# A change to a kernel

A Trainium2 kernel in raw Bass. Each change is traced through the code before it is run; then its result is given, and at the end why.

## The inputs

From the reference program:

~~~python
D_MODEL = 1024
BATCH = 1
SEQ = 256
DEPTH = 2
CTX_LEN = 256
GRID_W = 64
N_MIXERS = 4
Q_BLOCK = 128
ROPE_THETA = 10000.0
NORM_EPS = 1e-6
N_MOD = 9
D_FF = 2816
NEG_INF = -1e30
DA_QK_DIM = 64
DA_HEADS = D_MODEL // (2 * DA_QK_DIM)
DA_V_DIM = 2 * DA_QK_DIM
DA_QKV = 2 * DA_HEADS * 2 * DA_QK_DIM + DA_HEADS * DA_V_DIM
GA_HEAD_DIM = 128
GA_HEADS = D_MODEL // GA_HEAD_DIM
GA_KV_HEADS = 2
MLA_HEADS = 16
MLA_Q_RANK = 256
MLA_KV_RANK = 128
MLA_NOPE_DIM = 64
MLA_ROPE_DIM = 32
MLA_V_DIM = 64
SWA_HEAD_DIM = 64
SWA_HEADS = D_MODEL // SWA_HEAD_DIM
SWA_KV_HEADS = 2
WINDOW = 128
BAND = Q_BLOCK + 2 * WINDOW
ROPE_THETA_2 = 500000.0
ROPE_DIM = 16
DSA_HEADS = 8
DSA_HEAD_DIM = 64
DSA_NOPE_DIM = DSA_HEAD_DIM - ROPE_DIM
DSA_KV_RANK = 128
DSA_V_DIM = 64
IDX_HEADS = 4
IDX_DIM = 64
INDEX_TOPK = 256
SB_HEADS = 8
SB_HEAD_DIM = 64
ML_HEADS = 4
ML_HEAD_DIM = 128
ML_CHUNK = 64
ML_CONV = 4
N_BRANCHES = 3
BRANCH_WIDTH = 512
DSA_Q_WIDTH = DSA_HEADS * DSA_HEAD_DIM
def setup_inputs(seed=0):
    out = dict(first_inputs(seed))
    for name, value in second_inputs(seed + 1).items():
        if name != "x":
            out[name + "_2"] = value
    return out
def setup_inputs(seed=0):
    import zlib
    import numpy as np
    out = dict(_drawn_inputs(seed))
    spreads = {}
    factors = {'da_subln': 4.095,
     'ga_q_norm': 8.0,
     'ga_k_norm': 8.0,
     'dsa_kv_norm_w_2': 8.0,
     'ml_i_bias_2': 182.065,
     'ml_f_bias_2': 3.047,
     'ml_norm_w_2': 8.0,
     'norm_w_2': 4.714,
     'final_norm_w_2': 22.691}
    for name, (base, spread) in spreads.items():
        noise = np.random.default_rng([zlib.crc32(name.encode()), seed]).standard_normal(out[name].shape)
        drawn = base * np.exp(spread * noise) if base else spread * noise
        out[name] = __import__('jax').numpy.asarray(drawn.astype(out[name].dtype))
    for name, factor in factors.items():
        out[name] = (out[name] * factor).astype(out[name].dtype)
    return out
~~~

## The kernel

This version passes the check below. Parts that the changes do not touch are left out, as marked.

~~~python
from contextlib import ExitStack
import math
import numpy as np
import concourse.bass as bass
from concourse import mybir
F32 = mybir.dt.float32
F32R = mybir.dt.float32r
ACT = mybir.ActivationFunctionType
ALU = mybir.AluOpType
AX = mybir.AxisListType
P = 128
D = 1024
KC = D // P
S = 256
# ... lines 15 to 21 left out
DA_HEADS, DA_QK, DA_V = 8, 64, 128
# ... lines 23 to 75 left out
NTH_OF_KIND = [KINDS[:n + 1].count(k) for n, k in enumerate(KINDS)]
HALVES = len(HALF_SLOT)
COLS = dict(cond=KC * 2, ada_b=DEPTH * 72 * 2, norm_g=DEPTH * 6 * KC * 2, lam=4, subln=1, gaq=1,
            gak=1, norm2=DEPTH * KC, final=KC, kvn=DEPTH, mln=DEPTH * 4, conv=DEPTH * ML_TAPS * 8,
            gate_bias=DEPTH, eps=1, one=1)
COL_AT = {}
_n = 0
for _name, _w in COLS.items():
# ... lines 84 to 91 stand in the diff
    _n = 0
    for _name, _w in _tabs.items():
        TAB_AT[_name] = _n
        _n += _w
NTABS, NHTABS = sum(TABS.values()), sum(HTABS.values())
# ... lines 97 to 104 left out
ODD_ROWS = dict(idx_k=0, krope=64, ml_f=96, ml_i=100, idx_w=104)
# ... lines 106 to 108 left out
def program(nc, wk, x_in, cols_in, crow_in, tabs_in, htabs_in, trig_in, uk_in, uv_in, out):
    with ExitStack() as ctx:
        def sem(name):
            return ctx.enter_context(nc.semaphore(name))
# ... lines 113 to 129 left out
        trig = place("fixed", "trig", 2 * S)
# ... lines 131 to 147 left out
        mix = place("mixer", "mix", 30 * S)
# ... lines 149 to 160 left out
        kr = place("second", "kr", S)
        ik = place("second", "ik", S)
        iq = place("second", "iq", 2 * S)
# ... lines 164 to 168 left out
        dq = place("second", "dq", 4 * S)
# ... lines 170 to 182 left out
        tmp = place("second", "tmp", 2 * S)
# ... lines 184 to 200 left out
        ps = [ctx.enter_context(nc.psum_tensor(f"ps{i}", [P, 512], F32)) for i in range(8)]
        bankA, bankV, bankN, bankM = ps[0:2], ps[2:4], ps[4], ps[5]
# ... lines 203 to 223 left out
        a_free = sem("a_free")
        v_free = sem("v_free")
# ... lines 226 to 241 left out
        yr_ready = sem("yr_ready")
        y_copied = sem("y_copied")
        yc_copied = sem("yc_copied")
# ... lines 245 to 252 stand in the diff
        hn_ready = sem("hn_ready")
        s_full = sem("s_full")
        max_ready = sem("max_ready")
# ... lines 256 to 273 left out
        def tab(name, a=0, b=None):
            n = TAB_AT[name]
            if name in TABS:
                return tabs[:, n + a:n + (TABS[name] if b is None else b)]
            return htabs[:, n + a:n + (HTABS[name] if b is None else b)]
# ... lines 279 to 297 left out
        def tile(buf, k, a=0, n=S):
            return buf[:, k * S + a:k * S + a + n]
# ... lines 300 to 302 left out
        DA_V_AT, DA_PROB, DA_PT, DA_TMP = 0, 16 * S, 24 * S, 28 * S
        GA_Q, GA_K, GA_V_AT, GA_PROB, GA_PT, GA_TMP = 0, 8 * S, 12 * S, 16 * S, 20 * S, 24 * S
# ... lines 305 to 311 left out
        DA_BESIDE = 2 * (2 * DA_HEADS - 3)
        def da_tile(n):
            m = n // 2 + DA_HEADS * (n % 2)
            return qk[:, m * TT:(m + 1) * TT]
# ... lines 316 to 319 left out
        DA_UNITS = [(h, qt, 0 if qt < 2 else S) for h in range(DA_HEADS) for qt in range(4)]
# ... lines 321 to 323 left out
        def _(sp):
# ... lines 325 to 344 left out
            sp.dma_start(trig[:, :], trig_in[0]).then_inc(trig_ready, 16)
            load(FT + FT // 2 + ADA_BY[0] - FIRST_A + 16)
            sp.wait_ge(rope_ready, 16)
            sp.dma_start(trig[:, :], trig_in[1]).then_inc(trig_ready, 16)
# ... lines 349 to 352 left out
            sp.dma_start(trig[:, :], trig_in[2]).then_inc(trig_ready, 16)
# ... lines 354 to 367 left out
            sp.wait_ge(out_done, 32)
        @block.tensor
        def _(pe):
# ... lines 371 to 377 stand in the diff
                mm(bank, hi, x_lo, start=False, stop=False, skip_group_check=skip)
                return mm(bank, lo, x_hi, start=False, stop=last, skip_group_check=skip)
            def weights(h):
                pe.wait_ge(wlo_ready, h + 1)
            def keep_clock(bank, n):
                for _ in range(n):
                    mm(bank[:, 0:P], tab("ident"), tab("ident"), start=True, stop=True)
            def bank_a():
                nonlocal a
                if a >= 2:
                    pe.wait_ge(a_free, a - 1)
                a += 1
                return bankA[(a - 1) % 2]
            def bank_v():
                nonlocal v
                if v >= 2:
                    pe.wait_ge(v_free, v - 1)
                v += 1
                return bankV[(v - 1) % 2]
# ... lines 397 to 437 left out
                mm(bankN[:, 0:S], tab("ones"), tile(sq2, 0), start=True, stop=False)
                pe.wait_ge(sq_ready, sq_seen + ADDED + 1)
                mm(bankN[:, 0:S], tab("ones"), tile(sq2, ADDED), start=False, stop=False)
# ... lines 441 to 444 left out
                    last = mm(bankN[:, 0:S], tab("ones"), tile(sq2, c), start=False, stop=c == KC - 1)
# ... lines 446 to 542 left out
                    last = nc.tensor.transpose(bankM[:, to:to + 2], shift_row(s, t * P, P), tab("ident")[0:2, 0:2])
# ... lines 544 to 569 left out
            def ffn_out(T, sub):
# ... lines 571 to 577 left out
                for j in range(FT - NW):
                    weights(H + j)
                    pe.wait_ge(hlo_ready, hids + j + 1)
                    for m in range(KC):
                        if j == 0:
                            if OUT_BANK[m] == 4:
                                pe.wait_ge(rstd_ready, norms)
                            elif OUT_BANK[m] in (0, 1):
                                pe.wait_ge(a_free, a - 1 + OUT_BANK[m])
                            elif OUT_BANK[m] in (2, 3):
                                pe.wait_ge(v_free, v - 3 + OUT_BANK[m])
# ... lines 589 to 593 left out
                pe.wait_ge(hlo_ready, hids + FT - 1)
                for n, (m, j) in enumerate(tail):
                    if tail.index((0, FT - 1)) == n:
                        weights(H + FT - 1)
                        pe.wait_ge(hlo_ready, hids + FT)
# ... lines 599 to 645 left out
            def values(toks, xh=u_hi, xl=u_lo, stride=TT, after=None, count=KC, amid=None):
                nonlocal H, parts
                for t in range(toks):
                    if t == 0:
                        weights(H)
                    bank = bank_a()[:, 0:256]
                    for k in range(KC):
                        if t == 0 and k == 4:
                            weights(H + 1)
                        if t == toks - 1 and k == 4 and amid:
                            amid()
                        h, n = H + k // 4, k % 4 * 256
                        x_h, x_l = (x[:, k * stride + t * P:k * stride + (t + 1) * P] for x in (xh, xl))
                        mm(bank, x_h, half_hi(h, n, n + 256), start=k == 0, stop=False)
                        mm(bank, x_l, half_hi(h, n, n + 256), start=False, stop=False)
                        last = mm(bank, x_h, half_lo(h, n, n + 256), start=False, stop=k == KC - 1)
                        if t == toks - 1 and k % 4 == 3:
                            last.then_inc(half_done, 1)
                    if t < toks - 1:
                        last.then_inc(part_done, 1)
                        parts += 1
# ... lines 667 to 676 stand in the diff
                    if u >= 2:
                        pe.wait_ge(e_ready, units + u - 1)
                    specs[u]["scores"](ps[2 + u % 2:3 + u % 2] if beside else ps[2 * (u % 2):2 * (u % 2) + 2])\
                        .then_inc(s_full, 1)
                def turn(u):
                    pe.wait_ge(p_ready, units + u + 1)
                    if u == 0 and free:
                        pe.wait_ge(*free)
                    if u >= 2:
                        pe.wait_ge(pt_ready, units + u - 1)
                    for kt in range(specs[u]["kt"]):
                        last = nc.tensor.transpose(ps[5 + u % 2][:, kt * P:(kt + 1) * P],
                                                   specs[u]["prob"](u % 2, kt), tab("ident"))
                    last.then_inc(pt_full, 1)
                def blend(u):
                    nonlocal ofree
                    sp_ = specs[u]
                    pe.wait_ge(pt_ready, units + u + 1)
                    if sp_["first"]:
                        if ofree >= 2:
                            pe.wait_ge(o_free, ofree - 1)
# ... lines 698 to 736 left out
            def project_out(T, parted=False):
                nonlocal o_seen, a, H
                o_seen += KC
                first = a
# ... lines 741 to 786 left out
            mm(ps[7][:, 0:2], tab("ones"), small[:, 0:2], start=True, stop=True).then_inc(lam_sum, 1)
            for sub in range(6):
# ... lines 789 to 807 left out
                    continue
                first = a
                pair = [bank_a(), bank_a()]
# ... lines 811 to 823 stand in the diff
                            pe.wait_ge(rope_ready, 2 * h + 2)
                        if u == DA_BESIDE + 1:
                            pe.wait_ge(a_free, a)
                        elif u:
                            pe.wait_ge(e_ready, u if u != DA_BESIDE + 2 else u - 1)
# ... lines 829 to 842 left out
                    def blend(u):
                        h, qt, klo = DA_UNITS[u]
                        pe.wait_ge(pt_ready, u + 1)
                        if u == 0:
                            pe.wait_ge(a_free, first + 19)
# ... lines 848 to 851 left out
                        for kt in range(kts):
                            v_at = DA_V_AT + (klo // P + kt) * D + h * P
                            last = mm(ps[4 if h % 2 else 7][:, qt * P:(qt + 1) * P], mix[:, v_at:v_at + P],
                                      mix[:, n + kt * P:n + (kt + 1) * P], start=kt == 0, stop=kt == kts - 1)
                        last.then_inc(o_done, 1)
                    def head_sum(h):
                        nonlocal hss
                        pe.wait_ge(o_free, h + 1)
                        mm(ps[4 if h % 2 else 7][:, 0:TT], tab("ones"), da_tile(2 * h),
                           start=True, stop=True).then_inc(hs_done, 1)
                        hss += 1
                    units = len(DA_UNITS)
                    for s in range(4):
                        if s == 3:
# ... lines 866 to 880 stand in the diff
                            head_sum(u // 4 - 1)
# ... lines 882 to 888 stand in the diff
                            out_blocks(outs, DA_OUT_BESIDE[u])
                    blend(units - 1)
                    ofree += DA_HEADS
                    out_blocks(outs, (5,))
                    head_sum(DA_HEADS - 1)
                    out_blocks(outs, (6, 7))
                    project_out(TT, True)
                else:
                    def place_of(t):
                        return (GA_K + t * TT, TT) if t < 2 else ((t - 2) * S, S)
                    def head_sum(t):
                        nonlocal hss
                        n, w = place_of(t)
                        if t >= 2:
                            pe.wait_ge(hr_ready, hss - 1)
# ... lines 904 to 919 stand in the diff
                        specs[0]["scores"](ps[0:2]).then_inc(s_full, 1)
                    for t in range(2, 10):
                        if t > 2:
                            project(1, S)
# ... lines 924 to 931 stand in the diff
                            if qt == 0:
                                pe.wait_ge(rope_ready, 16 + 2 + h + 1)
                            kv = GA_K + h // 4 * TT
                            return mm(banks[0][:, 0:TT], mix[:, GA_Q + h * S + qt * P:GA_Q + h * S + (qt + 1) * P],
                                      mix[:, kv:kv + TT], start=True, stop=True)
                        specs.append(dict(
                            scores=scores, kt=4, col=qt * P, first=qt == 0,
                            prob=lambda b, kt: mix[:, GA_PROB + b * 512 + kt * P:GA_PROB + b * 512 + (kt + 1) * P],
                            value=lambda kt, h=h: mix[:, GA_V_AT + kt * 256 + h // 4 * P:GA_V_AT + kt * 256 + (h // 4 + 1) * P],
                            pt=lambda b, kt: mix[:, GA_PT + b * 512 + kt * P:GA_PT + b * 512 + (kt + 1) * P]))
                    values(4, after=behind_values, amid=first_scores)
                    softmax_units(specs, None, (a_free, a), True)
                    project_out(S)
            for lay in range(DEPTH):
                first = a
                if lay:
                    h_sums_late()
                else:
                    pe.wait_ge(y_copied, 3 * KC + 2)
                    keep_clock(ps[5], 13)
                    norm_sum(S, sq_ready, sq_seen, src=sq2, stride=S)
                    sq_seen += KC
# ... lines 954 to 960 stand in the diff
                    if n == 0:
                        pe.wait_ge(rope_ready, 26 + 8 * lay + 4)
                    qt, h = divmod(n, IDX_HEADS)
                    r = slice(64 * (h % 2), 64 * (h % 2) + 64)
                    mm(bank_v()[:, 0:P * (qt + 1)], tile(iq, h // 2, qt * P, P)[r, :],
                       ik[r, 0:P * (qt + 1)], start=True, stop=True).then_inc(b2["idx_done"], 1)
# ... lines 967 to 975 stand in the diff
                    if t == 4:
                        pe.wait_ge(b2["iwT_ready"], lay + 1)
                        for i in range(2):
                            n = 16 + i * GATES
                            nc.tensor.transpose(ps[4][:, n:n + GATES], iwT[0:GATES, i * P:(i + 1) * P],
                                                tab("ident")[0:GATES, 0:GATES])
                        mm(ps[4][0:4, S:TT], tab("ident", 4, 8)[0:GATES, :], iwT[0:GATES, :], start=True, stop=True)\
                            .then_inc(b2["iwT_done"], 1)
                    if t == 7:
                        pe.wait_ge(hn_ready, 18 + lay + 1)
                        for i in range(2):
# ... lines 987 to 996 stand in the diff
                values(2, uh2, ul2, S)
                index_scores(6)
                index_scores(7)
                values(2, uh2, ul2, S)
                pe.wait_ge(b2["gates_ready"], lay + 1)
                for k, src in enumerate((2, 4)):
                    for t in range(2):
                        last = nc.tensor.transpose(ps[4][:, (2 * k + t) * 4:(2 * k + t) * 4 + 4],
                                                   rows(src, t * P, P),
                                                   tab("ident")[0:4, 0:4])
                last.then_inc(b2["gateT_done"], 1)
                def sb_first(h):
                    if h == 0:
                        pe.wait_ge(a_free, first + 15)
                    elif h == 2:
                        pe.wait_ge(v_free, v)
# ... lines 1013 to 1026 left out
                def sb_third(h):
                    n = 8 * lay + h
                    pe.wait_ge(b2["a_ready"], n + 1)
                    if h == 0:
                        pe.wait_ge(a_free, first + 19)
# ... lines 1032 to 1120 left out
                for p in range(BRANCHES):
                    for half in range(4):
                        if (p, half) in ((0, 3), (1, 0)):
                            for h in range(4 * p, 4 * p + 4):
                                pe.wait_ge(o_free, ofree - DSA_HEADS + h + 1)
# ... lines 1126 to 1154 left out
        def _(act):
# ... lines 1156 to 1160 left out
            def step(ins):
                nonlocal steps
                ins.then_inc(act_step, 1)
                steps += 1
                act.wait_ge(act_step, steps)
# ... lines 1166 to 1273 left out
            def ffn(T, nth):
                nonlocal a, v, hid, y_seen
                nc.scalar.preload_act_table_set("silu_and_others")
                def hidden_high(j):
                    nonlocal hid
                    act.wait_ge(v_free, v + j + 1)
# ... lines 1280 to 1282 left out
                for j in range(FT):
                    used()
                    f(hidden[:, j * T:(j + 1) * T], bankA[a % 2][:, 0:T], ACT.Silu).then_inc(a_free, 1)
# ... lines 1286 to 1306 left out
            def tiles(count, evacuate, behind=None):
                nonlocal a
                for m in range(count):
                    used()
                    evacuate(m, bankA[a % 2]).then_inc(a_free, 1)
# ... lines 1312 to 1314 left out
            def value_tiles(toks, evacuate, count=None):
                nonlocal a, parts
                for t in range(count or toks):
# ... lines 1318 to 1323 left out
                    evacuate(t, bankA[a % 2]).then_inc(a_free, 1)
# ... lines 1325 to 1334 left out
            def da_tail(sub):
# ... lines 1336 to 1343 left out
                for i in range(NW):
# ... lines 1345 to 1347 left out
                    f(sq[:, m * TT + S:(m + 1) * TT], banks[i][:, S:TT], ACT.Square).then_inc(a_free, 1)
# ... lines 1349 to 1353 left out
            def exponentials(specs, ni, scale, u):
                act.wait_ge(max_ready, units + u + 1)
                if u >= 2:
                    act.wait_ge(pt_full, units + u - 1)
                for i in range(ni):
                    src, dst = specs[u](u % 2, i)
# ... lines 1360 to 1363 left out
            def softmax_units(specs, ni, scale, heads_out, beside=None, between=None, begun=0):
                nonlocal units, ofree
                N = len(specs)
                def turned(u):
                    act.wait_ge(pt_full, units + u + 1)
                    if u >= 2:
                        act.wait_ge(o_done, units + u - 1)
                    src, dst = specs[u](u % 2, None)
                    f(dst, src, ACT.Copy).then_inc(pt_ready, 1)
                def output(u):
# ... lines 1374 to 1376 left out
                    act.wait_ge(o_done, units + u + 1)
                    ofree += 1
                    heads_out(u // (N // 8), ps[7 if ofree % 2 else 4]).then_inc(o_free, 1)
# ... lines 1380 to 1397 left out
            def shift_copy(s):
                act.wait_ge(row_done, s + 1)
                f(shift_row(s), bankV[s % 2][0:2, 0:2 * P], ACT.Copy).then_inc(row_copied, 1)
            act.wait_ge(x_ready, 16)
            for sub in range(6):
# ... lines 1403 to 1424 left out
                elif sub == 1:
# ... lines 1426 to 1430 left out
                    f(da_tile(2), ps[7][:, :], ACT.Copy).then_inc(a_free, 1)
# ... lines 1432 to 1450 left out
                    def head_root(h):
                        act.wait_ge(hs_done, h + 1)
                        if h >= 2:
                            act.wait_ge(hn_ready, h - 1)
                        b = (h % 2) * TT
                        rms_inverse(hr[:, b:b + TT], ps[4 if h % 2 else 7][:, :], DA_V).then_inc(hr_ready, 1)
                    def head_high(h):
                        act.wait_ge(hn_ready, h + 1)
# ... lines 1459 to 1476 left out
                else:
# ... lines 1478 to 1483 left out
                    def head_root(t):
                        w = TT if t < 2 else S
                        act.wait_ge(hs_done, DA_HEADS + t + 1)
                        if t >= 2:
                            act.wait_ge(hn_ready, DA_HEADS + t - 1)
# ... lines 1489 to 1494 left out
                    def v_tile(t, bank):
                        if t in (1, 2):
                            head_root(7 + t)
                        return f(mix[:, GA_V_AT + t * 256:GA_V_AT + (t + 1) * 256], bank[:, 0:256], ACT.Copy)
                    value_tiles(4, v_tile, 3)
                    def last_values():
# ... lines 1501 to 1503 left out
                        v_tile(3, bankA[a % 2]).then_inc(a_free, 1)
                        a += 1
# ... lines 1506 to 1512 stand in the diff
                            if i is None:
                                return ps[5 + b][:, :], mix[:, GA_PT + b * 512:GA_PT + (b + 1) * 512]
                            return ps[2 * b][:, :], mix[:, GA_PROB + b * 512:GA_PROB + (b + 1) * 512]
# ... lines 1516 to 1528 left out
            for lay in range(DEPTH):
# ... lines 1530 to 1550 left out
                def behind(t):
                    if t == 3:
                        hss = 18 + lay
                        act.wait_ge(hs_done, hss + 1)
                        act.wait_ge(hn_ready, hss)
                        rms_inverse(tile(prob, 0), ps[7][:, 0:S], DSA_R).then_inc(hr_ready, 1)
                    if t == 4:
                        act.wait_ge(v_free, v + 1)
# ... lines 1559 to 1630 left out
                    if g == 3:
                        merge_raw(13)
                step(last)
# ... lines 1634 to 1640 stand in the diff
                        def spec(b, i, nk=P * (qt + 1)):
                            if i is None:
                                return ps[5 + b][:, 0:nk], tile(pt, b, 0, nk)
# ... lines 1644 to 1652 left out
                act.wait_ge(a_free, a)
# ... lines 1654 to 1670 left out
                for m in range(KC):
# ... lines 1672 to 1677 left out
                    act.wait_ge(v_free, v)
                    f(tile(sq2, m), tile(hT, m), ACT.Square).then_inc(sq_ready, 1)
            norm(S)
            assert H == K == HALVES
        @block.vector
        def _(dve):
# ... lines 1684 to 1690 stand in the diff
                ins.then_inc(dve_step, 1)
                steps += 1
            def step(ins):
                mark(ins)
                dve.wait_ge(dve_step, steps)
# ... lines 1696 to 1742 left out
            def pre(sub, T):
# ... lines 1744 to 1747 left out
                def low_part(j):
                    c, s = divmod(j, T // S)
                    dve.wait_ge(u_ready, u_n + j + 1)
# ... lines 1751 to 1768 left out
            def pre_part(sub, s):
# ... lines 1770 to 1775 left out
                for j in range(KC + behind):
                    if j >= behind:
                        c = j - behind
                        u_n += 1
                        dve.wait_ge(u_ready, u_n)
# ... lines 1781 to 1790 left out
            def post_part(sub, s, in_bank=()):
# ... lines 1792 to 1795 left out
                for c in range(KC + 1):
                    if c < KC:
# ... lines 1798 to 1802 left out
                        else:
                            tt(yT[:, n:n + S], yT[:, n:n + S], r, ALU.mult).then_inc(yr_ready, 1)
                        yrs += 1
                    if c:
                        n = (c - 1) * TT + s * S
                        dve.wait_ge(yr_ready, yrs - (c < KC))
                        tt(hT[:, n:n + S], hT[:, n:n + S], yT[:, n:n + S], ALU.add).then_inc(h_ready, 1)
# ... lines 1810 to 1844 left out
            def post(sub, T):
# ... lines 1846 to 1848 left out
                for c in range(KC + 1):
                    if c < KC:
                        n = c * TT
                        tt(yT[:, n:n + T], yT[:, n:n + T], rstd[:, 0:T], ALU.mult).then_inc(yr_ready, 1)
                        yrs += 1
                    if c:
# ... lines 1855 to 1859 left out
                        tt(hT[:, to:to + T], hT[:, n:n + T], yT[:, n:n + T], ALU.add).then_inc(h_ready, 1)
# ... lines 1861 to 1871 left out
            def ffn(T, nth):
                nonlocal H, a, v, hids, y_n, y_seen
                def hidden_low(j):
                    nonlocal hids
                    b = hids % NH * TT
                    dve.wait_ge(hhi_ready, hids + 1)
# ... lines 1878 to 1880 left out
                for j in range(FT):
# ... lines 1882 to 1887 left out
                    dve.wait_ge(a_free, a + 1)
                    dve.wait_ge(half_done, H + 2)
                    h = hidden[:, j * T:(j + 1) * T]
                    tt(h, bankV[v % 2][:, 0:T], h, ALU.mult).then_inc(v_free, 1)
# ... lines 1892 to 1930 left out
            def y_lows(T, count=KC):
                nonlocal a
                for m in range(count):
                    lows(1)
# ... lines 1935 to 1954 stand in the diff
                hns += 1
                dve.wait_ge(hr_ready, hns)
                stt(x, x, gain, r, ALU.mult, ALU.mult).then_inc(hn_ready, 1)
            def softmax_units(specs, ni, scale, mix_lambda=False, beside=None, ahead=True, between=None):
                nonlocal units
                N = len(specs)
                def maxima(u):
                    dve.wait_ge(s_full, units + u + 1)
                    k = SM_UNIT + 16 * (u % 2)
                    if u >= 2:
                        dve.wait_ge(e_ready, units + u - 1)
                    if specs[u][1] is None:
                        for i in range(ni):
                            mark(nc.vector.tensor_reduce(small[:, k + i:k + i + 1], specs[u][0](u % 2, i), AX.X, ALU.max))
                        peak = small[:, k:k + ni]
                    else:
                        if u >= 2:
                            dve.wait_ge(pt_full, units + u - 1)
                        src, dst, mask = specs[u][1](u % 2)
# ... lines 1974 to 1977 left out
                def probabilities(u):
                    dve.wait_ge(e_ready, units + u + 1)
# ... lines 1980 to 1991 left out
                for u in range(N):
                    first = ahead and not (u == 0 and between)
# ... lines 1994 to 2003 left out
            tt(small[:, 0:2], col("lam", 0, 2), col("lam", 2, 2), ALU.mult).then_inc(dve_step, 1)
# ... lines 2005 to 2017 left out
            mark(tt(modt[:, 0:4 * FIRST_P], bankM[:, 0:4 * FIRST_P], col("ada_b", 0, 4 * FIRST_P), ALU.add))
# ... lines 2019 to 2021 left out
            for sub in range(6):
# ... lines 2023 to 2025 left out
                if sub == 0:
                    low()
# ... lines 2028 to 2036 stand in the diff
                    da_rope(1)
                    lows(6)
                    a, parts = a + 32, parts + 12
                    specs = []
                    for u, (h, qt, klo) in enumerate(DA_UNITS):
                        w = TT - klo
                        specs.append((
                            lambda b, i, w=w, u=u: da_banks(u)[i][:, 0:w], None,
                            lambda b, w=w: [mix[:, DA_PROB + b * 1024 + i * 512:DA_PROB + b * 1024 + i * 512 + w]
# ... lines 2046 to 2050 left out
                    def head_low(h):
# ... lines 2052 to 2055 left out
                        tt(u_lo[:, b], uT[:, b], u_hi[:, b].bitcast(F32), ALU.subtract).then_inc(olo_ready, 1)
# ... lines 2057 to 2077 left out
                    dve.wait_ge(a_free, a)
                    next_input(sub)
                    H += NW
                else:
                    def place_of(t):
                        return (GA_K + t * TT, TT) if t < 2 else ((t - 2) * S, S)
                    def ga_norm(t):
                        n, w = place_of(t)
                        b = (t % 2) * TT
                        head_norm(mix[:, n:n + w], col("gak" if t < 2 else "gaq"), hr[:, b:b + w])
                    def ga_rope(t):
# ... lines 2089 to 2095 stand in the diff
                        lows(1)
                        ga_norm(t - 2)
                        if t >= 4:
# ... lines 2099 to 2103 left out
                    specs = [(lambda b, i: ps[2 * b][:, :], None,
                              lambda b: [mix[:, GA_PROB + b * 512:GA_PROB + (b + 1) * 512]]) for _ in GA_UNITS]
# ... lines 2106 to 2109 left out
                    for h in range(GA_HEADS):
                        dve.wait_ge(o_free, DA_HEADS + h + 1)
                        b = slice(h * TT, h * TT + S)
                        tt(u_lo[:, b], uT[:, b], u_hi[:, b].bitcast(F32), ALU.subtract).then_inc(olo_ready, 1)
# ... lines 2114 to 2121 left out
            for lay in range(DEPTH):
                norms += 1
                if lay == 0:
                    ones = mlv[:, :].rearrange("p (g e) -> p g e", e=129)[:, :, 128:129]
# ... lines 2126 to 2131 left out
                for c in range(KC + behind):
# ... lines 2133 to 2136 left out
                    if c >= behind:
                        u_n += 1
                        dve.wait_ge(u_ready, u_n)
                        tt(tile(ul2, c - behind), tile(t2, c - behind), tile(uh2, c - behind).bitcast(F32),
                           ALU.subtract).then_inc(ulo_ready, 1)
                first = a
# ... lines 2143 to 2155 left out
                ts(rows(6), gate[ODD_ROWS["ml_f"]:ODD_ROWS["ml_f"] + 4, 0:S], gate_bias("ml_f"), None,
                   ALU.add).then_inc(v_free, 1)
# ... lines 2158 to 2160 left out
                xs = [kr[:, :], ik[:, :], tile(iq, 0), tile(iq, 1)] + [tile(dq, k) for k in range(4)]
                def index_scores(n):
# ... lines 2163 to 2167 left out
                    dst = sc if h == 0 else tile(tmp, h % 2, 0, w)
                    ts(dst, bankV[v % 2][:, 0:w], 0.0, iwn[:, n:n + 1], ALU.max, ALU.mult).then_inc(v_free, 1)
                    v += 1
                    dve.wait_ge(v_free, v)
                    if h:
                        step(tt(sc, sc, dst, ALU.add))
                    if h == IDX_HEADS - 1:
                        diag = score[:, qt * S + qt * P:qt * S + w]
                        step(tt(diag, diag, tab("causalfar"), ALU.add))
                for t in range(1, 15):
                    lows(1)
                    if t == 5:
# ... lines 2180 to 2186 stand in the diff
                        step(stt(rows(6), rows(6), 0.0, rows(0), ALU.min, ALU.subtract))
                        step(nc.vector.tensor_tensor_scan(rows(5), rows(7),
                                                          rows(6), 0.0, ALU.mult, ALU.add))
                    if t == 7:
                        dve.wait_ge(b2["iwT_done"], lay + 1)
                        step(ts(rows(1), ps[4][0:4, S:TT], gate_bias("ml_i"), None, ALU.add))
                        step(tt(rows(2), rows(1), rows(5), ALU.subtract))
                        step(nc.vector.tensor_tensor_scan(rows(3), rows(2),
                                                          rows(2), 0.0, ALU.max, ALU.max))
                        tt(rows(4), rows(5), rows(3),
# ... lines 2197 to 2208 left out
                def sb_softplus(h):
# ... lines 2210 to 2214 left out
                    tt(sx(h % 2, 0), sx(h % 2, 0), tab("strict01"), ALU.mult).then_inc(b2["sp"], 1)
# ... lines 2216 to 2240 left out
                for i in range(12):
                    lows(1)
                    if i < 8:
                        if i == 0:
                            dve.wait_ge(a_free, first + 27)
# ... lines 2246 to 2252 left out
                    else:
                        j = i - 8
                        dve.wait_ge(a_free, first + 31 + 4 + j + 1)
                        dve.wait_ge(b2["sbkeep"], 4 * lay + j + 1)
                        tt(tile(zt, 4 + j), tile(zt, 4 + j), tile(sbq, j), ALU.mult).then_inc(b2["sbr"], 1)
                top8 = small[:, SM_TOP:SM_TOP + 8]
                for i in range(12):
                    lows(1)
                    if i >= 8:
                        j = i - 8
                        branch_low(0, j)
                        dve.wait_ge(a_free, first + 31 + 12 + j + 1)
# ... lines 2265 to 2343 left out
                def latent_out(j):
                    dve.wait_ge(b2["o_pair"], 4 * lay + j + 1)
                    tt(tile(zt, j), ps[5 + j % 2][:, 0:S], tile(zt, j), ALU.mult).then_inc(b2["dbr"], 1)
# ... lines 2347 to 2350 left out
                for p in range(BRANCHES):
                    if p:
                        dve.wait_ge(b2["merged"], 2 * lay + p)
                    for m in range(KC):
# ... lines 2355 to 2362 left out
                        if p:
                            part = tile(tmp, m % 2)
                            tt(part, bankV[v % 2][:, 0:S], gate, ALU.mult).then_inc(v_free, 1)
# ... lines 2366 to 2372 left out
                            dve.wait_ge(v_free, v)
# ... lines 2374 to 2378 left out
                        else:
                            tt(to, bankV[v % 2][:, 0:S], gate, ALU.mult).then_inc(v_free, 1)
# ... lines 2381 to 2387 left out
                    dve.wait_ge(v_free, v)
# ... lines 2389 to 2391 left out
                for m in range(KC):
                    H += 1
                    dve.wait_ge(half_done, H)
                    tt(tile(hT, m), bankV[v % 2][:, 0:S], tile(hT, m), ALU.add).then_inc(v_free, 1)
# ... lines 2396 to 2408 left out
            dve.wait_ge(v_free, v)
# ... lines 2410 to 2415 left out
class Stream:
# ... lines 2417 to 2433 left out
    def values(self, w, c0, c1):
        for c in range(c0, c1, 2 * P):
            self.slot((w, c, c + 2 * P))
# ... lines 2437 to 2525 left out
def tables():
# ... lines 2527 to 2531 left out
    trig = np.empty((3, P, 2 * S), f)
    for n, rot in enumerate((64, 128)):
# ... lines 2534 to 2537 left out
        trig[n, :, 0:S] = np.cos(ang).T[j]
        trig[n, :, S:2 * S] = np.sin(ang).T[j] * np.where(p % 2 == 0, -1, 1)[:, None]
    inv = (f(500000.0) ** (-np.arange(0, ROPE, 2, dtype=f) / f(ROPE))).astype(f)
    ang = (t.astype(f)[:, None] * inv[None]).astype(f)
    j, r = p % 8, p % 64
# ... lines 2543 to 2550 stand in the diff
    out["neg_ones"] = -np.ones((P, P))
    strict, incl, full = p[:, None] < p[None], p[:, None] <= p[None], np.ones((P, P), bool)
    strict, incl = (np.concatenate([m, full, m], 1) for m in (strict, incl))
    out["strict01"], out["strictneg"], out["incl01"] = strict * 1.0, np.where(strict, 0, NEG), incl * 1.0
# ... lines 2555 to 2560 left out
    assert all(out[k].shape == (P, n) for t in (TABS, HTABS) for k, n in t.items())
    return [np.concatenate([out[k] for k in t], 1).astype(f) for t in (TABS, HTABS)] + [trig]
def kernel(**inputs):
# ... lines 2564 to 2574 left out
    tabs, htabs, trig = tables()
# ... lines 2576 to 2585 left out
~~~

## The check

Each version is built for the chip and then run in the instruction-level simulator with its race detector on. The run must end, and the outputs must be finite and agree with the reference within bounds. A version can fail by a data race, a semaphore race, a deadlock, NaN or inf, wrong values, a read of memory that it has not written, or a refusal by the build. The simulator fills memory that was never written with NaN and refuses most reads of bytes that still belong to an earlier tile.

## Change 1, to the kernel above

~~~diff
--- before.py
+++ after.py
@@ -84,8 +84,10 @@
     COL_AT[_name] = _n
     _n += _w
 NCOLS = _n
-TABS = dict(swap_pair=P, ident=P, ones=P)
-HTABS = dict(swap_half=P, neg_tri=P, neg_ones=P, strict01=384, strictneg=384, incl01=384,
+SWAP_PAIR = [p ^ 1 for p in range(32)]
+SWAP_HALF = [p ^ 8 for p in range(32)]
+TABS = dict(ident=P, ones=P)
+HTABS = dict(neg_tri=P, neg_ones=P, strict01=384, strictneg=384, incl01=384,
              causalneg=P, causalfar=P, sel=512)
 TAB_AT = {}
 for _tabs in (TABS, HTABS):
@@ -245,8 +247,6 @@
         yx_done = sem("yx_done")
         yx_free = sem("yx_free")
         h_ready = sem("h_ready")
-        rot_done = sem("rot_done")
-        rot_free = sem("rot_free")
         rope_ready = sem("rope_ready")
         hs_done = sem("hs_done")
         hr_ready = sem("hr_ready")
@@ -371,7 +371,7 @@
             mm = nc.tensor.matmul
             H = a = v = parts = norms = 0
             sq_seen = ulo_seen = y_seen = h_seen = y_sums = h_sums = 0
-            rots = hss = units = ofree = hids = 0
+            hss = units = ofree = hids = 0
             o_seen = y_copies = yc_copies = out_first = 0
             def three(bank, hi, lo, x_hi, x_lo, first, last, skip=False):
                 mm(bank, hi, x_hi, start=first, stop=False, skip_group_check=skip)
@@ -667,10 +667,6 @@
                     if after and t < count:
                         after(t)
                 H += 2
-            def rotate(swap, src):
-                nonlocal rots
-                mm(bank_v()[:, 0:S], tab(swap), src, start=True, stop=True).then_inc(rot_done, 1)
-                rots += 1
             def softmax_units(specs, beside=None, free=None, begun=False):
                 nonlocal units, ofree
                 def scores(u):
@@ -811,13 +807,6 @@
                 a += 1
                 first_columns(pair, ps[7], sub == 4, lambda bank: ffn_context_sums(sub - 1, bank))
                 if sub == 1:
-                    def turn_column(n):
-                        nonlocal rots
-                        pe.wait_ge(a_free, first + n + 1 + (16 if n > 2 else 0))
-                        if rots:
-                            pe.wait_ge(rot_free, rots)
-                        mm(ps[6][:, 0:S], tab("swap_pair"), da_tile(n)[:, 0:S], start=True, stop=True).then_inc(rot_done, 1)
-                        rots += 1
                     def scores(u):
                         h, qt, klo = DA_UNITS[u]
                         if qt == 0:
@@ -866,15 +855,13 @@
                             scores(0)
                             values(4, after=lambda t: scores(1) if t == 2 else None)
                         else:
-                            values(4, after=turn_column if s == 0 else None, count=2)
+                            values(4)
                     for u in range(units):
                         if 0 < u < units - 1:
                             scores(u + 1)
                         turn(u)
                         if u:
                             blend(u - 1)
-                        if u % 2 == 0 and u <= DA_BESIDE:
-                            turn_column(u // 2 + 2)
                         if u < DA_BESIDE:
                             half_column(bankA[(a - 1) % 2] if u % 2 else bank_a(), u % 2, TT, u_hi, u_lo, TT)
                         if u % 4 == 3 and u >= 7:
@@ -882,7 +869,6 @@
                         if u in DA_OUT_BESIDE:
                             if u == 28:
                                 pe.wait_ge(e_ready, DA_BESIDE + 2)
-                                pe.wait_ge(rot_free, rots)
                                 out_first = a
                                 outs = [bank_a(), bank_a(), ps[6]]
                                 a += 1
@@ -904,16 +890,11 @@
                         pe.wait_ge(a_free, first + max(t + 1, 3 * (t % 2)))
                         mm(ps[6 + t % 2][:, 0:w], tab("ones"), sq[:, n:n + w], start=True, stop=True).then_inc(hs_done, 1)
                         hss += 1
-                    def turn_head(t):
-                        pe.wait_ge(hn_ready, DA_HEADS + t + 1)
-                        n = place_of(t)[0]
-                        rotate("swap_pair", mix[:, n:n + S])
                     def behind_values(t):
                         if t < 2:
                             head_sum(8 + t)
-                        turn_head(6 + t)
                         if t == 3:
-                            pe.wait_ge(v_free, v - 1)
+                            pe.wait_ge(v_free, v)
                             specs[1]["scores"](ps[2:4]).then_inc(s_full, 1)
                     def first_scores():
                         pe.wait_ge(a_free, first + 13)
@@ -924,8 +905,6 @@
                         if t == 2:
                             keep_clock(ps[5], 6)
                         head_sum(t - 2)
-                        if t >= 4:
-                            turn_head(t - 4)
                     specs = []
                     for h, qt, klo in GA_UNITS:
                         def scores(banks, h=h, qt=qt):
@@ -954,7 +933,6 @@
                 ulo_seen += KC
                 keep_clock(ps[5], 11)
                 two_columns([bank_v(), bank_a()], S, uh2, ul2, S, ulo_ready, ulo_seen)
-                turning = [kr[:, :], ik[:, :], tile(iq, 0), tile(iq, 1)] + [tile(dq, k) for k in range(4)]
                 if lay == 0:
                     pe.wait_ge(htabs_ready, 16)
                 def index_scores(n):
@@ -967,9 +945,6 @@
                 for t in range(1, 15):
                     project(1, S, uh2, ul2, S)
                     if t == 2:
-                        pe.wait_ge(v_free, v)
-                        rotate("swap_half", turning[0])
-                        rotate("swap_half", turning[1])
                         pe.wait_ge(a_free, first + 1)
                         mm(ps[7][:, 0:S], tab("ones"), tile(zt, 0), start=True, stop=True).then_inc(hs_done, 1)
                         hss += 1
@@ -987,10 +962,6 @@
                             last = nc.tensor.transpose(ps[7][:, i * P:(i + 1) * P], ckv[:, i * P:(i + 1) * P],
                                                        tab("ident"))
                         last.then_inc(b2["ckvt_done"], 1)
-                    if t in (4, 6, 8):
-                        pe.wait_ge(a_free, first + t - 1)
-                        rotate("swap_half", turning[t - 2])
-                        rotate("swap_half", turning[t - 1])
                     if t in (10, 12, 14):
                         index_scores(t - 10)
                         index_scores(t - 9)
@@ -1506,7 +1477,6 @@
                     def ga_beside(u):
                         if u in (4, 5, 8, 9):
                             high_part(u % 2)
-                    v += 10
                     specs = []
                     for h, qt, klo in GA_UNITS:
                         def spec(b, i):
@@ -1634,7 +1604,7 @@
                 rms_inverse(small[:, L + 24:L + 32], small[:, L + 16:L + 24], ML_HD).then_inc(b2["mln_rstd"], 1)
                 for m in range(14, 16):
                     merge_raw(m)
-                v += 17
+                v += 9
                 specs = []
                 for h in range(DSA_HEADS):
                     for qt in range(2):
@@ -1684,7 +1654,7 @@
             ts, tt, stt = nc.vector.tensor_scalar, nc.vector.tensor_tensor, nc.vector.scalar_tensor_tensor
             H = K = a = v = parts = 0
             steps = norms = 0
-            t_n = u_n = rots = hns = units = hids = 0
+            t_n = u_n = hns = units = hids = 0
             adas = ada_halves = o_n = yrs = y_adds = y_n = y_seen = yc_n = 0
             def mark(ins):
                 nonlocal steps
@@ -1935,20 +1905,10 @@
                     dve.wait_ge(a_free, a + 1)
                     a += 1
                     add_squares(m, T)
-            def rope(x, cos, sin, scratch, bank=None):
-                nonlocal v, rots
-                rots += 1
-                dve.wait_ge(rot_done, rots)
-                if bank is None:
-                    tt(scratch, bankV[v % 2][:, 0:S], sin, ALU.mult).then_inc(v_free, 1)
-                    v += 1
-                else:
-                    tt(scratch, bank[:, 0:S], sin, ALU.mult).then_inc(rot_free, 1)
+            def rope(x, cos, sin, scratch, swap):
+                step(nc.vector.stream_shuffle(scratch, x, swap))
+                mark(tt(scratch, scratch, sin, ALU.mult))
                 step(tt(x, x, cos, ALU.mult))
-                if bank is None:
-                    dve.wait_ge(v_free, v)
-                else:
-                    dve.wait_ge(rot_free, rots)
                 tt(x, x, scratch, ALU.add).then_inc(rope_ready, 1)
             def head_norm(x, gain, r):
                 nonlocal hns
@@ -2028,9 +1988,11 @@
                 if sub in FFN_SUBS:
                     ffn(T, FFN_SUBS.index(sub))
                 elif sub == 1:
+                    da_first = a
                     def da_rope(n):
+                        dve.wait_ge(a_free, da_first + n + 1 + (16 if n > 2 else 0))
                         rope(da_tile(n)[:, 0:S], trig[:, 0:S], trig[:, S:2 * S],
-                             mix[:, DA_TMP + n % 2 * S:DA_TMP + n % 2 * S + S], ps[6])
+                             mix[:, DA_TMP + n % 2 * S:DA_TMP + n % 2 * S + S], SWAP_PAIR)
                     lows(3)
                     dve.wait_ge(trig_ready, 16)
                     da_rope(0)
@@ -2089,7 +2051,7 @@
                         n = place_of(t)[0]
                         dve.wait_ge(hn_ready, DA_HEADS + t + 1)
                         rope(mix[:, n:n + S], trig[:, 0:S], trig[:, S:2 * S],
-                             mix[:, GA_TMP + t % 2 * S:GA_TMP + t % 2 * S + S])
+                             mix[:, GA_TMP + t % 2 * S:GA_TMP + t % 2 * S + S], SWAP_PAIR)
                     lows(2)
                     dve.wait_ge(trig_ready, 32)
                     for t in range(2, 10):
@@ -2180,7 +2142,11 @@
                         head_norm(ckv[:, :], col("kvn", lay), tile(prob, 0))
                     if t in (2, 4, 6, 8):
                         for j in (t - 2, t - 1):
-                            rope(xs[j], trig[:, 0:S], trig[:, S:2 * S], tile(tmp, j % 2))
+                            if j < 2:
+                                dve.wait_ge(v_free, v)
+                            else:
+                                dve.wait_ge(a_free, first + j)
+                            rope(xs[j], trig[:, 0:S], trig[:, S:2 * S], tile(tmp, j % 2), SWAP_HALF)
                     if t == 5:
                         dve.wait_ge(b2["gate_soft"], lay + 1)
                         mark(nc.vector.memset(rows(7), 1.0))
@@ -2543,8 +2509,6 @@
     inside = (r < ROPE)[:, None]
     trig[2, :, 0:S] = np.where(inside, np.cos(ang).T[j], 1)
     trig[2, :, S:2 * S] = np.where(inside, np.sin(ang).T[j] * np.where(r < 8, -1, 1)[:, None], 0)
-    out["swap_pair"] = (p[:, None] == (p ^ 1)[None]) * 1.0
-    out["swap_half"] = ((p[:, None] == (p ^ 8)[None]) & inside) * 1.0
     out["ident"] = np.eye(P)
     out["ones"] = np.ones((P, P))
     out["neg_tri"] = -1.0 * (p[:, None] >= p[None])
~~~

### Trace

1. Hunks in order.
- Tables: `swap_pair` and `swap_half` leave `TABS`/`HTABS`; two 32-entry lists arrive.
- Semaphores `rot_done` and `rot_free` go.
- PE: `rots`, `rotate`, `turn_column` and `turn_head` go, with their waits on `a_free`, `rot_free`, `hn_ready` and `v_free`. The GA wait `v - 1` becomes `v`. Bank `ps[6]` and both `bankV` banks lose users.
- ACT: `v += 10` goes; `v += 17` becomes 9.
- DVE: `rope` uses `stream_shuffle` into scratch. New waits: `a_free` from `da_first`, `v_free, v`, and `a_free, first + j`.
- `tables()` drops two entries.

2. Tables. `tab` takes offsets from `TAB_AT`, rebuilt from the same dicts that `tables()` concatenates, and the assert walks those dicts. No printed line still names a swap table. The load of `tabs` is in left-out lines.

3. Is the permutation the same? The old matrix had a one at (p, p^1). 1 and 8 are below 32, so p^1 and p^8 stay inside a 32-partition group; both maps are their own inverse, so direction cannot matter. `swap_half` was also masked by `inside`, r = p % 64 < 16. Now rows outside receive real data, but `trig[2]` sine is 0 there, and p^8 maps r < 16 into r < 16. Finite times 0 gives the old zero. The old matmul also read all 128 rows of `kr` and `ik`, so they were already written and finite.

4. Operand legality. The Trainium skill lists STREAM_SHUFFLE as a VectorE op with a 32-way permute; source and scratch are [128, 256] in SBUF, distinct buffers (`qk` to `mix`, `mix` 24S.. against `GA_K`/`GA_Q`, `kr`/`iq`/`dq` to `tmp`). The builder's signature is not printed.

5. Order inside `rope`. The skill warns that the DRAIN does not make a same-engine read-after-write safe. The shuffle is in `step`, so `dve.wait_ge(dve_step, steps)` precedes the scratch multiply and also the overwrite of x. The multiply is only marked; the cosine multiply is stepped. With steps = s before, shuffle makes s+1 (waited), multiply s+2, cosine s+3 (waited), so the add sees both. Reuse of scratch: rope n+2 writes what rope n's add read; rope n+1's steps lie between, and VectorE is strict FIFO.

6. DA readiness. PE waited `first + n + 1 + (16 if n > 2 else 0)`; DVE now waits the same from `da_first`. n=0: +1. n=2: +3, the copy `f(da_tile(2), ps[7]...)`. n=3: +20, after 3 columns and 16 value tiles. n=15: +32, matching `a + 32`. Is `da_first` PE's `first`? DVE's `a` is an absolute count in `ffn` (`dve.wait_ge(a_free, a + 1)`), and `da_first` is taken before the +32. The lines just before the branch are left out, but a lag would also break the FFN waits that follow.

7. Could the new DA wait deadlock? Rotation n in the old code itself waited on the same `a_free` value, later in PE order. DVE now needs a strict subset of what it needed, from the same place in its stream.

8. `ps[6]` in DA. The removed `rot_free` wait at u = 28 guarded only rope reads of `ps[6]`; no printed DA line before `outs` writes it any more. `ps[7]`, holding tile 2, is reused by `blend(0)`, which still has `pe.wait_ge(a_free, first + 19)`. Scores still wait `rope_ready, 2 * h + 2`.

9. GA readiness. `ga_rope` keeps `dve.wait_ge(hn_ready, DA_HEADS + t + 1)`, incremented by the `stt` that finishes x. Scores wait 16 + 2 + h + 1: 19 for h=0, after both K ropes and one Q rope; 26 for h=7.

10. Removed `hn_ready` waits of `turn_head(8)` and `turn_head(9)`: did these protect `ps[6]` and `ps[7]`? `head_sum(8)` and `head_sum(9)` write them, ACT `head_root` reads them, and softmax then transposes into `ps[6]` at u = 1. `turn(0)` waits `free`, which is `(a_free, a)`. ACT runs `head_root(8)` in `v_tile(1)` and `head_root(9)` in `v_tile(2)`, both before `v_tile(3)` increments `a_free`. ACT is strict FIFO, so the final count puts both reads first. The output into `ps[7]` comes later still.

11. GA bank V. At t = 3 the old code had just issued rotation 9, so `v - 1` left that one outstanding in the other bank. No rotation remains; `v_free >= v` asks for all earlier V tiles to be freed, which DVE does in the preceding FFN. `rope` no longer increments `v_free`, PE no longer increments `v`, and ACT drops its 10 (t = 0..5 plus 6..9). All three agree, and 10 is even, so bank parity holds.

12. Second-part counts. Old 17 = 1 gate bank + 8 rotations + 8 index scores; 9 = 1 + 8. PE and DVE each drop 8. ACT's `act.wait_ge(v_free, v + 1)` refers to the gate bank and is unaffected. Index score 0 takes the bank after the gate's, on PE and DVE alike. ACT lines between there and `v += 9` are partly left out.

13. Readiness of `kr` and `ik`. PE waited `v_free, v` with the gate bank counted. DVE's old `rope` read `bankV[v % 2]` as the first rotation, so its `v` already equals that count at t = 2. The same condition now stands before the shuffle, and it reaches past the gate matmul, so earlier users of the `tmp` bytes on PE are behind it.

14. Readiness of `iq` and `dq`. Old: t=4 waited first+3 for j=2,3; t=8 waited first+7 for j=6,7. New: first+2, first+3, up to first+7. The even j waits are one lower. Could j=2 land only at count 3? Count 1 is the latent column (PE waits `first + 1` for its square sum), then `project(1, ...)` adds one tile per t. With tiles evacuated in `xs` order, j is count j; the evacuation list is left out. PE's 1 + 14 = 15 matches `first + 15`. `tmp` meets `index_scores` only from t = 10, on the same engine.

15. Weighing. The riskiest new access is the shuffle of `tile(iq, 0)` behind `a_free, first + 2`, closed by `dve.wait_ge(a_free, first + j)` together with the one-tile-per-project order. The transposes into `ps[6]` in GA come next, closed by `(a_free, a)`. No printed line yields a fault, so the forecast is that the version passes, with left-out loads and counts as the remaining risk.

Verdict before the run: it passes the check (chance of passing: 86 in 100).

### Result

The version passed the check.

## Why change 1 passed

A near version deadlocked:

~~~text
DeadlockException: Deadlock detected!
simulate(): machine quiescent with 53 timeline(s) still parked — deadlock:
  core 0 I-10698: parked on SemWait { wait: SyncWait { sync_type: semaphore, id: 144, ant_name: Some("hlo_ready"), wait_mode: sem_ge_imm, wait_value: Some(79), wait_reg: None }, receive_overhead_ns: 29 }
  core 0 I-107
~~~

From that version to this one:

~~~diff
--- before.py
+++ after.py
@@ -895,5 +895,5 @@
                             head_sum(8 + t)
                         if t == 3:
-                            pe.wait_ge(v_free, v - 1)
+                            pe.wait_ge(v_free, v)
                             specs[1]["scores"](ps[2:4]).then_inc(s_full, 1)
                     def first_scores():
@@ -1478,5 +1478,4 @@
                         if u in (4, 5, 8, 9):
                             high_part(u % 2)
-                    v += 10
                     specs = []
                     for h, qt, klo in GA_UNITS:
@@ -1606,5 +1605,5 @@
                 for m in range(14, 16):
                     merge_raw(m)
-                v += 17
+                v += 9
                 specs = []
                 for h in range(DSA_HEADS):
~~~

The rotations of GA and of the second part used to pass through `bankV` (DA's used `ps[6]`), and PE, ACT and DVE each keep their own `v`. Removing them means every count must shrink. ACT's copy is easiest to miss, because ACT never touched a rotation: it only skipped over them with `v += 10` and `v += 17`. Deleting the first and writing `v += 9` (one gate bank plus eight index scores) keeps ACT equal to what DVE increments.

The near version kept `v += 10`, so ACT entered the FFN after the GA mixer 10 too high. There `hidden_high(j)` waits `act.wait_ge(v_free, v + j + 1)`. FT is 2816 / 128 = 22, and DVE's loop adds 22 to `v_free`. With the surplus, j = 11 asks for exactly the 22nd, and j = 12 asks for a 23rd that cannot come. Three earlier FFNs give 66 on `hlo_ready`; twelve more give 78. The message shows a waiter, likely PE's `pe.wait_ge(hlo_ready, hids + j + 1)`, parked at 79, which is j = 12. Where ACT issues `hidden_high` within the FFN is left out, but the number fits.

The kept `v += 17` would put ACT a further 8 high in each layer for later waits on `v_free`; not run, since the hang comes first. The rule comes from the code: a wait cannot pass a count that no instruction supplies.

On a chip. No chip run of this version is shown, and a pass in the simulator leaves that open.

The trace in hindsight. The forecast was right. Steps 11 and 12 decided it: they checked that PE, DVE and ACT drop the same 10 rotations in GA, and that 17 = 1 + 8 + 8 becomes 9 = 1 + 8. Recounted, both hold, and the near version's stop at 79 is what a surplus of 10 gives.



Steps 2, 6, 8, 12 and 14 rested partly on left-out lines: the table loads, DVE's `a` at `da_first`, DA's own transposes, some ACT lines, and the evacuation order behind `first + j`. Step 4 left the builder's signature for `stream_shuffle` open. The pass settles these for the build and the simulator. The trace ranked the `iq` shuffle riskiest; the near version shows that ACT's counts were the more fragile place.

To carry over. When work that used a shared bank ring is removed, recount that ring's counter on every engine, including an engine that only skips the entries with a lump `v += n`. A surplus there asks a later wait for increments that never come.
